# A change to a kernel

A Trainium2 kernel in raw Bass. Each change is traced through the code before it is run; then its result is given, and at the end why.

## The inputs

From the reference program:

~~~python
D_MODEL = 1024
BATCH = 1
SEQ = 512
DEPTH = 2
DEC_BATCH = 8
DEC_SEQ = 1
PAST_LEN = 2048
PAGE_SIZE = 128
N_A_LAYERS = DEPTH // 2
N_B_LAYERS = DEPTH - N_A_LAYERS
D_FF = 2816
HG_HEADS = 8
HG_DK = D_MODEL // HG_HEADS
HG_DV = D_MODEL // HG_HEADS
HG_CHUNK = 64
MLA_HEADS = 8
QK_NOPE = 128
QK_ROPE = 64
V_HEAD = 128
KV_RANK = 256
Q_RANK = 384
ROPE_THETA = 10000.0
Q_BLOCK = 128
EPS = 1e-6
SM_SCALE = (QK_NOPE + QK_ROPE) ** -0.5
kernel_name = 'hgrn2_mla_yoco_macaron_step'
_drawn_inputs = setup_inputs
def setup_inputs(seed: int = 0) -> dict:
    key = jax.random.key(seed)
    ks = iter(jax.random.split(key, 40))
    D = D_MODEL
    n_pages = PAST_LEN // PAGE_SIZE
    n_pool = (DEC_BATCH * n_pages * 5) // 4
    def nrm(shape, scale):
        return scale * jax.random.normal(next(ks), shape, jnp.float32)
    def gain(shape):
        return 1.0 + nrm(shape, 0.02)
    page_table = jax.random.permutation(next(ks), n_pool)[: DEC_BATCH * n_pages]
    page_table = page_table.reshape(DEC_BATCH, n_pages).astype(jnp.int32)
    return {
        'x_prompt': nrm((BATCH, SEQ, D), 1.0),
        'x_sample': nrm((DEC_BATCH, DEC_SEQ, D), 1.0),
        'c_prompt': nrm((BATCH, D), 1.0),
        'c_sample': nrm((DEC_BATCH, D), 1.0),
        'state_hgrn': nrm((N_A_LAYERS, DEC_BATCH, HG_HEADS, HG_DK, HG_DV), 0.5),
        'cache_ckv': nrm((n_pool, PAGE_SIZE, KV_RANK), 1.0),
        'cache_krope': nrm((n_pool, PAGE_SIZE, QK_ROPE), 1.0),
        'page_table': page_table,
        'w_ada': nrm((DEPTH, D, 9 * D), 0.5 * D ** -0.5),
        'b_ada': nrm((DEPTH, 9 * D), 0.02),
        'g_norm': gain((DEPTH, 3, D)),
        'w_ffn_gu': nrm((DEPTH, 2, D, 2 * D_FF), D ** -0.5),
        'w_ffn_down': nrm((DEPTH, 2, D_FF, D), D_FF ** -0.5),
        'hg_w_in': nrm((N_A_LAYERS, D, 4 * D), D ** -0.5),
        'hg_lb': nrm((N_A_LAYERS + 1, D), 0.5),
        'hg_g_out': gain((N_A_LAYERS, D)),
        'hg_w_out': nrm((N_A_LAYERS, D, D), D ** -0.5),
        'kv_w_ada': nrm((D, 2 * D), 0.5 * D ** -0.5),
        'kv_b_ada': nrm((2 * D,), 0.02),
        'kv_g_norm': gain((D,)),
        'kv_w_down': nrm((D, KV_RANK + QK_ROPE), D ** -0.5),
        'kv_g_latent': gain((KV_RANK,)),
        'kv_w_uk': nrm((KV_RANK, MLA_HEADS, QK_NOPE), KV_RANK ** -0.5),
        'kv_w_uv': nrm((KV_RANK, MLA_HEADS, V_HEAD), KV_RANK ** -0.5),
        'q_w_down': nrm((N_B_LAYERS, D, Q_RANK), D ** -0.5),
        'q_g_norm': gain((N_B_LAYERS, Q_RANK)),
        'q_w_up': nrm((N_B_LAYERS, Q_RANK, MLA_HEADS, QK_NOPE + QK_ROPE), Q_RANK ** -0.5),
        'attn_w_out': nrm((N_B_LAYERS, MLA_HEADS * V_HEAD, D), (MLA_HEADS * V_HEAD) ** -0.5),
        'g_final': gain((D,)),
    }
def setup_inputs(seed=0):
    import zlib
    import numpy as np
    out = dict(_drawn_inputs(seed))
    spreads = {}
    factors = {'cache_ckv': 5.157,
     'cache_krope': 8.0,
     'g_norm': 3.114,
     'hg_g_out': 8.0,
     'kv_g_norm': 8.438,
     'kv_g_latent': 8.012,
     'q_g_norm': 8.0,
     'g_final': 2.732,
     'kv_b_ada': 2.759}
    for name, (base, spread) in spreads.items():
        noise = np.random.default_rng([zlib.crc32(name.encode()), seed]).standard_normal(out[name].shape)
        drawn = base * np.exp(spread * noise) if base else spread * noise
        out[name] = __import__('jax').numpy.asarray(drawn.astype(out[name].dtype))
    for name, factor in factors.items():
        out[name] = (out[name] * factor).astype(out[name].dtype)
    return out
~~~

## The kernel

This version passes the check below. Parts that the changes do not touch are left out, as marked.

~~~python
from contextlib import ExitStack, contextmanager
import concourse.bass as bass
from concourse import mybir
F32 = mybir.dt.float32
F32R = mybir.dt.float32r
U32 = mybir.dt.uint32
I32 = mybir.dt.int32
ALU = mybir.AluOpType
ACT = mybir.ActivationFunctionType
AX_X = mybir.AxisListType.X
P = 128
D = 1024
KD = D // P
NP = 512
NS = 8
NT = NP + NS
HT = NT // 2
# ... lines 18 to 23 left out
RK = KV // P
RQ = 384
QK = RQ // P
ROPE = 64
# ... lines 28 to 30 left out
SEQS = 1 + NS
# ... lines 32 to 37 left out
ADA_W = 256
ADA_L = 9 * D // ADA_W
C_L0, C_KV, C_L1 = 0, 72, 88
NMOD = 160
# ... lines 42 to 44 left out
K_ID, K_ROT, K_CAUS, K_COMB, K_NEW, K_END = 0, 128, 256, 384, 400, 464
# ... lines 46 to 61 left out
    def add(self, key, by=1):
        self.n[key] = self.n.get(key, 0) + by
    def at(self, key, extra=0, times=1):
        v = self.n.get(key, 0) * times + extra
        if self.i is not None and self.per.get(key, 0):
            return self.i * (self.per[key] * times) + v
        return v
# ... lines 69 to 74 left out
        before = dict(self.n)
# ... lines 76 to 84 left out
def hgrn_events(project):
    t = (lambda a, n: [("tiles", a, n)]) if project else (lambda a, n: [])
    ada = (lambda j: [("ada", j, 0)]) if project else (lambda j: [])
    comb = (lambda j: [("comb", j, 0)]) if project else (lambda j: [])
    g = lambda kind, j=0: [(kind, j, 0)]
    return (g("vt") + t(0, 3) + g("level", 0) + t(3, 3) + g("level", 1) + t(6, 3) + g("level", 2) + t(9, 3)
            + g("level", 3) + t(12, 2) + g("outer", 0) + t(14, 2) + ada(0) + g("level", 4) + t(16, 2) + comb(0)
            + g("level", 5) + t(18, 2) + g("outer", 1) + t(20, 2) + g("level", 6) + t(22, 2) + g("level", 7)
# ... lines 93 to 99 stand in the diff
    with ctx:
        at = [(nc.sbuf_base + 63) // 64 * 64]
        def place(name, shape, dt=F32, where=None):
            words = 1
            for s in shape[1:]:
                words *= s
            off = at[0] if where is None else where
            if where is None:
                at[0] += (4 * words + 63) // 64 * 64
            return nc.alloc_sbuf_tensor_at(name, list(shape), dt, offset=off)
# ... lines 110 to 118 left out
        def sem(name):
            return ctx.enter_context(nc.semaphore(name))
        x = place("x", [P, KD, NT])
        hn_hi = place("hn_hi", [P, KD, NT], F32R)
        hn_lo = place("hn_lo", [P, KD, NT], F32R)
# ... lines 124 to 126 left out
        mods = place("mods", [P, NMOD, SEQS])
        bias = place("bias", [P, NMOD])
        vec = place("vec", [P, NVEC])
        amod = place("amod", [P, KD, SEQS])
# ... lines 131 to 136 left out
        comb = cst[0:2 * SEQS, K_COMB:K_COMB + SEQS]
        newmask = cst[0:H, K_NEW:K_NEW + 64]
        ident_r = place("ident_r", [P, P], F32R)
        ones = place("ones", [P, P])
        eps = place("eps", [P, 1])
# ... lines 142 to 147 stand in the diff
        lmask = place("lmask", [P, 8, P], U32, tabs)
        lat = at[0]
        ck_hi = place("ck_hi", [P, RK, NT], F32R)
        ck_lo = place("ck_lo", [P, RK, NT], F32R)
        kr2 = place("kr2", [P, NT])
# ... lines 153 to 158 left out
        sq = place("sq", [P, 2, NT])
        root = place("root", [P, NT])
        rstd = place("rstd", [P, NT])
        tn = place("tn", [P, 2, NT])
        tt = place("tt", [P, 2, NT])
# ... lines 164 to 198 left out
        pair = [ps[:, 2 * b:2 * b + 2, 0:HT] for b in range(3)]
        def two(ap):
            return ap.rearrange("p (h n) -> p h n", h=2)
# ... lines 202 to 208 left out
        slot_used = sem("slot_multiplied")
# ... lines 210 to 215 left out
        x_placed = sem("x_placed")
        rows_copied = sem("ada_rows_copied")
# ... lines 218 to 223 stand in the diff
        tn_done = sem("normed_chunk")
        aff_done = sem("modulated_chunk")
        hn_done = sem("hn_chunk_split")
        gate_done = sem("gate_chunk_multiplied")
        gate_read = sem("gate_chunk_read")
        up_read = sem("up_chunk_read")
        hid_done = sem("hidden_chunk_split")
        res_done = sem("residual_chunk_multiplied")
        x_upd = sem("x_chunk_updated")
        proj_mid = sem("first_chunk_of_slot_multiplied")
# ... lines 234 to 249 left out
        z_read = sem("latent_chunk_read")
        z_done = sem("latent_chunk_multiplied")
# ... lines 252 to 306 left out
        def _(sp):
# ... lines 308 to 338 left out
            def ffn(l, j, ada=None):
                for m0, mn, kn in ((0, MFA, MFA // 2), (MFA, MFB, MFB // 2)):
                    if ada is not None:
                        view, first = ada
# ... lines 343 to 415 left out
        def _(pool):
# ... lines 417 to 485 left out
        def _(pe):
            T = Tally()
            def split():
                pe.wait_ge(split_done, T.at("slot", 1))
            def slabs(kn, width):
                b = T.n.get("slot", 0) % RAW
                return (w_hi[:, b, 0:kn * width].rearrange("p (k n) -> p k n", k=kn),
                        w_lo[b][:, 0:kn * width].rearrange("p (k n) -> p k n", k=kn))
            def tile(out, wh, wl, xh, xl, start, stop):
                for t in range(2):
                    c = slice(t * HT, (t + 1) * HT)
                    pe.matmul(out[:, t, :], wh, xh[:, c], start=start, stop=False)
                    pe.matmul(out[:, t, :], wh, xl[:, c], start=False, stop=False)
                    mm = pe.matmul(out[:, t, :], wl, xh[:, c], start=False, stop=stop)
                return mm
            def chunk(out, hi, lo, col, xh, xl, kn, fresh=False):
                for k in range(kn):
                    if fresh:
                        pe.wait_ge(hn_done, T.at("hn", k + 1))
                    mm = tile(out, hi[:, k, col:col + P], lo[:, k, col:col + P], xh[:, k, :], xl[:, k, :],
                              k == 0, k == kn - 1)
                return mm
            def ada():
                hi, lo = slabs(KD, ADA_W)
# ... lines 510 to 540 left out
            def sum_squares(n, out=2):
                for c in range(n):
                    pe.wait_ge(sq_done, T.at("sq", c + 1))
                    for t in range(2):
                        mm = pe.matmul(pair[out][:, t, :], ones[:], sq[:, c % 2, t * HT:(t + 1) * HT],
                                       start=(c == 0), stop=(c == n - 1))
# ... lines 547 to 563 stand in the diff
                with T.loop(pe, 2, {"slot": 4, "res": 4}):
                    for q in range(2):
                        for s in range(2):
                            hi, lo = slabs(kn, 256)
                            split()
                            for m in range(2):
                                if s == 0:
                                    pe.wait_ge(x_upd, T.at("res", m + 1))
                                for k in range(kn):
                                    c = slice(m * P, (m + 1) * P)
                                    mm = tile(pair[m], hi[:, k, c], lo[:, k, c], hid_hi[:, s * kn + k, :],
                                              hid_lo[:, s * kn + k, :], s == 0 and k == 0, s == 1 and k == kn - 1)
                                if s == 1 and m == 0:
                                    mm.then_inc(res_done, 1)
                            mm.then_inc(slot_used, 1)
                            T.add("slot")
                        T.add("res", 2)
            def ffn(with_ada):
                for half, mn in ((0, MFA), (1, MFB)):
                    pe.wait_ge(x_upd, T.at("res", 2))
# ... lines 584 to 599 left out
                    down(mn // 2)
                if with_ada:
                    ada_comb()
            def out_projection(fresh):
# ... lines 604 to 615 stand in the diff
                def att():
                    b = T.n.get("att", 0) % 2
                    pe.wait_ge(att_read[b], T.at(f"att{b}", 1))
                    T.add("att")
# ... lines 620 to 626 stand in the diff
                            if k == 0:
                                if c == 0:
                                    split()
                                    if not first:
                                        pe.wait_ge(i_read, T.at("proj"))
                                elif c == 1:
                                    if not first:
                                        pe.wait_ge(g_read, T.at("proj"))
                                elif c == 2:
                                    split()
# ... lines 637 to 644 stand in the diff
                            if k == 7:
                                mm.then_inc(slot_used if c % 2 else proj_mid, 1)
                                if c % 2:
# ... lines 648 to 655 stand in the diff
                        ada_comb()
                    elif kind == "vt":
# ... lines 658 to 710 left out
            def hgrn_norm():
# ... lines 712 to 724 left out
                pe.wait_ge(root_done, T.at("root"))
# ... lines 726 to 733 left out
            for c in range(KD):
                if c >= 4:
                    pe.wait_ge(x_placed, c - 3)
# ... lines 737 to 740 left out
                mm = pe.transpose(ps[:, 7, c * NS:(c + 1) * NS], xs[:, c * P:(c + 1) * P], ident[0:NS, 0:NS])
            mm.then_inc(x_t, 1)
# ... lines 743 to 751 stand in the diff
                for q in range(2):
                    hgrn_step(hgrn_events(True), q, False)
            hgrn_step(hgrn_events(True), 0, False)
# ... lines 755 to 768 stand in the diff
            pe.wait_ge(z_read, 1)
            chunk(pair[0], hi, lo, 0, hn_hi, hn_lo, KD).then_inc(slot_used, 1)
            T.add("slot")
            pe.wait_ge(z_read, 2)
            sum_squares(RK, 1)
            pe.wait_ge(z_read, 3)
            for t in range(2):
                mm = pe.matmul(pair[0][:, t, :], rot, zr[:, t * HT:(t + 1) * HT], start=True, stop=True)
            mm.then_inc(z_done, 1)
            pe.wait_ge(lat_done, 1)
            pe.wait_ge(rope_done, 1)
            for t in range(5):
                b = 6 + t % 2
                if t >= 2:
                    pe.wait_ge(nat_read, t - 1)
                s, n = (slice(t * P, (t + 1) * P), P) if t < 4 else (slice(NP, NT), NS)
# ... lines 785 to 803 stand in the diff
            pe.wait_ge(lat_done, 2)
            for hp in range(4):
                hi, lo = slabs(QK, 384)
                split()
                if hp:
                    pe.wait_ge(o_read, 2 * hp - 1)
                chunk(pair[0], hi, lo, 0, qc_hi, qc_lo, QK).then_inc(q_done, 1)
                if hp:
                    pe.wait_ge(o_read, 2 * hp)
                chunk(pair[1], hi, lo, P, qc_hi, qc_lo, QK).then_inc(q_done, 1)
                pe.wait_ge(q_copied, 6 * hp + 1)
                chunk(pair[0], hi, lo, 2 * P, qc_hi, qc_lo, QK).then_inc(slot_used, 1)
# ... lines 816 to 820 left out
                hi, lo = slabs(RK, 256)
# ... lines 822 to 853 left out
                hi, lo = slabs(RK, 256)
# ... lines 855 to 956 left out
            hi, lo = slabs(RK, D)
            for h in range(H):
                o = ps[:, 0, h * NS:(h + 1) * NS]
                for r in range(RK):
                    wh, wl = hi[:, r, h * P:(h + 1) * P], lo[:, r, h * P:(h + 1) * P]
                    pe.matmul(o, wh, ol_hi[:, r, :, h], start=(r == 0), stop=False)
                    pe.matmul(o, wh, ol_lo[:, r, :, h], start=False, stop=False)
                    mm = pe.matmul(o, wl, ol_hi[:, r, :, h], start=False, stop=(r == 1))
            mm.then_inc(slot_used, 1)
# ... lines 966 to 974 stand in the diff
                for half in range(2):
                    w = 2 * t + half
# ... lines 977 to 982 left out
        def _(act):
# ... lines 984 to 1014 left out
            def squares(n, source):
                for c in range(n):
                    src = source(c)
                    if T.n.get("sq", 0) + c >= 2:
                        act.wait_ge(stats_done, T.at("sq", c - 1))
                    act.activation(sq[:, c % 2, :], src, ACT.Square).then_inc(sq_done, 1)
                T.add("sq", n)
            def take_root(n, out=2):
# ... lines 1023 to 1045 stand in the diff
                split_hi()
                act.wait_ge(gate_done, T.at("up", 1))
                if T.n.get("up", 0) >= 2:
                    act.wait_ge(up_read, T.at("up"))
                act.activation(two(sg[:, T.n.get("up", 0) % 2, :]), pair[0], ACT.Silu).then_inc(gate_read, 1)
                T.add("up")
                T.add("slot")
            def ffn(with_ada):
                for half, mn in ((0, MFA), (1, MFB)):
# ... lines 1055 to 1059 left out
                    if with_ada:
                        with T.loop(act, (mn - 4) // 2, {"slot": 4, "split": 4, "up": 2, "ada": 2}):
                            for q in range(2):
                                hidden()
                                ada()
# ... lines 1065 to 1078 stand in the diff
                    b = T.n.get("att", 0) % 2
                    T.add("att")
# ... lines 1081 to 1087 stand in the diff
                            if not j < 8 * (c + 1) <= j + n:
                                continue
                            if c == 0:
                                act.wait_ge(proj_mid, T.at("proj", 1, 2))
                                act.activation(two(sgq[:]), pair[0], ACT.Sigmoid).then_inc(act_part, 1)
                            elif c == 1:
                                act.wait_ge(slot_used, T.at("slot", 1))
                                act.activation(two(s1[:]), pair[1], ACT.Sigmoid)
                                act.activation(two(s2[:]), pair[1], ACT.Sigmoid, scale=-1.0).then_inc(f_read, 1)
                                T.add("slot")
                            elif c == 2:
                                act.wait_ge(proj_mid, T.at("proj", 2, 2))
                                act.activation(two(vv[:, 1 - q, :]), pair[0], ACT.Copy).then_inc(i_read, 1)
                            else:
                                act.wait_ge(slot_used, T.at("slot", 1))
                                act.activation(two(sgg[:]), pair[1], ACT.Sigmoid).then_inc(act_part, 1)
# ... lines 1104 to 1107 left out
                    elif kind == "vt":
                        src, done, count, read = att()
                        act.wait_ge(done, count)
                        act.activation(vn[:].rearrange("p c k -> p (c k)"), src, ACT.Copy).then_inc(read, 1)
                    elif kind == "kt":
                        src, done, count, read = att()
                        act.wait_ge(done, count)
                        act.activation(kn_n[:].rearrange("p c k -> p (c k)"), src, ACT.Copy).then_inc(read, 1)
                    elif kind == "outer":
                        src, done, count, read = att()
# ... lines 1118 to 1123 left out
                    elif kind == "out":
                        src, done, count, read = att()
                        act.wait_ge(done, count)
                        act.activation(og[:, bass.ds(h, 1), 0:NP], src.unsqueeze(1), ACT.Copy).then_inc(read, 1)
                    elif kind == "outs":
                        src, done, count, read = att()
# ... lines 1130 to 1137 left out
            def hgrn_norm():
                act.wait_ge(att_read[0], T.at("att0", 1))
                act.wait_ge(att_read[1], T.at("att1", 1))
                for h in range(H + 1):
# ... lines 1142 to 1148 left out
                    if h >= 1:
                        g = h - 1
                        act.wait_ge(stats_done, T.at("sq", 0 if h == H else -1))
                        if g >= 2:
                            act.wait_ge(hn_done, T.at("hnd", g - 1))
                        act.activation(two(tt[:, g % 2, :]), pair[g % 2], ACT.Sqrt, scale=1.0 / P, bias=eps[:, 0:1]
                                       ).then_inc(root_done, 1)
# ... lines 1156 to 1165 left out
            act.activation(scf[:].rearrange("p k s -> p (k s)"), ps[:, 4, 0:KD * SEQS], ACT.Silu).then_inc(start_c, 1)
            act.activation(vec[:], ps[:, 5, 0:NVEC], ACT.Copy).then_inc(start_c, 1)
            act.activation(bias[:, 0:C_L1], ps[:, 5, 128:128 + C_L1], ACT.Copy).then_inc(start_c, 1)
            act.activation(bias[:, C_L1:NMOD], ps[:, 5, 256:256 + NMOD - C_L1], ACT.Copy).then_inc(start_c, 1)
            act.wait_ge(low_ready, 1)
            act.activation(low[:, 1, :], low[:, 0, :], ACT.Sigmoid, scale=-1.0).then_inc(low_done, 1)
# ... lines 1172 to 1178 stand in the diff
            per = {"slot": 8, "split": 8, "ada": 4, "proj": 2, "att": 30, "att0": 15, "att1": 15, "head": 2}
            with T.loop(act, 3, per) as i:
# ... lines 1181 to 1190 left out
            act.wait_ge(z_done, 1)
            act.activation(two(z[:, 0, :]), pair[0], ACT.Copy).then_inc(z_read, 1)
            act.wait_ge(slot_used, T.at("slot", 1))
            act.activation(two(z[:, 1, :]), pair[1], ACT.Copy).then_inc(z_read, 1)
            T.add("slot")
            split_hi()
            act.wait_ge(slot_used, T.at("slot", 1))
            act.activation(two(zr[:]), pair[0], ACT.Copy).then_inc(z_read, 1)
            T.add("slot")
            act.wait_ge(z_read, 2)
            squares(RK, lambda c: z[:, c, :])
            take_root(RK, 1)
            for t in range(5):
                act.wait_ge(nat_t, t + 1)
                if t in (2, 3):
                    act.wait_ge(nat_out[t % 2], 32)
# ... lines 1207 to 1212 stand in the diff
            split_hi()
            act.wait_ge(z_done, 3)
            act.activation(two(qz[:, 0, :]), pair[0], ACT.Copy).then_inc(z_read, 1)
            act.wait_ge(slot_used, T.at("slot", 1))
            act.activation(two(qz[:, 1, :]), pair[1], ACT.Copy).then_inc(z_read, 1)
            T.add("slot")
            split_hi()
            act.wait_ge(slot_used, T.at("slot", 1))
            act.activation(two(qz[:, 2, :]), pair[0], ACT.Copy).then_inc(z_read, 1)
            T.add("slot")
            act.wait_ge(z_read, 6)
# ... lines 1224 to 1230 left out
            for hp in range(4):
# ... lines 1232 to 1246 left out
                src, done, count, read = att()
# ... lines 1248 to 1257 left out
                for u in range(9):
                    if u < 8:
                        w = 8 * hp + u
                        n = (u % 4 + 1) * P
                        src, done, count, read = att()
# ... lines 1263 to 1297 left out
                    T.add("seq")
            T.add("slot")
# ... lines 1300 to 1307 stand in the diff
                if t in (2, 3) and half == 0:
                    act.wait_ge(y_out[t % 2], 16)
                n = P if t < 4 else NS
                dst = ynat[:, t % 2, half * 512:(half + 1) * 512] if t < 4 else yns[:, half * 512:(half + 1) * 512]
                act.activation(dst, ps[0:n, 4 + w % 4, :], ACT.Copy).then_inc(y_copied, 1)
        @block.vector
        def _(dve):
            T = Tally()
            def link(ins):
                ins.then_inc(chain, 1)
                T.add("chain")
                dve.wait_ge(chain, T.at("chain"))
            def split_lo():
# ... lines 1321 to 1324 left out
                dve.wait_ge(hi_done, T.at("split", 1))
# ... lines 1326 to 1338 left out
            def ada_run(first, n):
# ... lines 1340 to 1342 left out
                if full:
                    with T.loop(dve, full, {"slot": 4, "split": 4, "comb": 4}) as i:
                        for j in range(4):
                            ada(i * 8 + 2 * (first + 4 + j))
                for j in range(4 + 4 * full, n):
                    ada(2 * (first + j))
            def split_act(src, hi, lo, done=None):
                link(dve.tensor_copy(hi, src))
# ... lines 1351 to 1356 stand in the diff
                                         vec[:, gain:gain + KD].unsqueeze(2).broadcast_to([P, KD, SEQS]), ALU.add, ALU.mult)
                if gate_base is not None:
                    if T.n.get("res", 0):
# ... lines 1360 to 1382 stand in the diff
                if col is not None:
                    add_mods(col)
                dve.wait_ge(slot_used, T.at("slot", 1))
                dve.wait_ge(gate_read, T.at("up", 2))
                if T.n.get("up", 0):
                    dve.wait_ge(hid_done, T.at("up"))
                dve.tensor_tensor(two(hf[:]), pair[1], two(sg[:, T.n.get("up", 0) % 2, :]), ALU.mult).then_inc(up_read, 1)
                dve.wait_ge(up_read, T.at("up", 2))
# ... lines 1391 to 1393 left out
            def residual(c, m):
                if m == 0:
                    dve.wait_ge(res_done, T.at("res", 1))
                else:
                    dve.wait_ge(slot_used, T.at("slot", 1))
                xc = x[:, bass.ds(c, 1), :]
                g0 = gate[:, bass.ds(c * SEQS, 1)]
                link(dve.tensor_tensor(t9[:, m, 0:NS], pair[m][:, 1, HT - NS:HT], gate[:, bass.ds(c * SEQS + 1, NS)],
                                       ALU.mult))
                for lo, hi, t in ((0, HT, 0), (HT, NP, 1)):
                    dve.scalar_tensor_tensor(xc[:, :, lo:hi], pair[m][:, t, 0:hi - lo].unsqueeze(1), g0,
# ... lines 1405 to 1417 stand in the diff
                done = 0
                def with_ada(m):
# ... lines 1420 to 1422 left out
                for half, mn in ((0, MFA), (1, MFB)):
# ... lines 1424 to 1426 left out
                    else:
# ... lines 1428 to 1434 left out
                                T.add("slot")
                        done += mn - 4
# ... lines 1437 to 1443 stand in the diff
                for s in range(4):
# ... lines 1445 to 1450 stand in the diff
                def att():
                    b = T.n.get("att", 0) % 2
                    T.add("att")
# ... lines 1454 to 1460 stand in the diff
                            if not j < 8 * (c + 1) <= j + n:
                                continue
                            if c == 0:
                                dve.wait_ge(act_part, T.at("proj", 1, 2))
                                dve.tensor_tensor(two(qs[:, 1 - q, :]), pair[0], two(sgq[:]), ALU.mult).then_inc(q_read, 1)
                            elif c == 1:
# ... lines 1467 to 1469 left out
                                dve.tensor_scalar(kk[:, 1 - q, :], s2[:], ub, None, ALU.mult).then_inc(fk_done, 1)
                                T.add("slot")
                            elif c == 3:
                                dve.wait_ge(act_part, T.at("proj", 2, 2))
                                dve.tensor_tensor(gg[:, bass.ds(hnext, 1), :].rearrange("p a (h n) -> p (a h) n", h=2),
                                                  pair[1], two(sgg[:]), ALU.mult).then_inc(g_read, 1)
# ... lines 1476 to 1482 left out
                    elif kind == "level":
                        src, done, count, read = att()
# ... lines 1485 to 1505 left out
                    elif kind == "state":
                        src, done, count, read = att()
# ... lines 1508 to 1510 left out
                        for c in range(1, 4):
                            ins = dve.scalar_tensor_tensor(st[:, c, :], st[:, c - 1, :], tot[:, NP - 8 + c:NP - 7 + c],
# ... lines 1513 to 1518 left out
                    elif kind == "outer":
                        src, done, count, read = att()
# ... lines 1521 to 1524 left out
                        for b in range(4):
                            t = 4 * j + b
                            ins = dve.scalar_tensor_tensor(ss[:, q, t, :], ss[:, q, t, :], fg[:, q, NP + t:NP + t + 1],
# ... lines 1528 to 1572 left out
            dve.tensor_tensor(sc18[:, :, SEQS:], scv, sc18[:, :, 0:SEQS], ALU.subtract).then_inc(sc_done, 1)
# ... lines 1574 to 1576 left out
            for c in range(KD):
                dve.wait_ge(x_t, c + 1)
                dve.tensor_copy(x[:, c, 0:NP], ps[:, c % 4, :]).then_inc(x_placed, 1)
            dve.wait_ge(x_t, KD + 1)
            dve.tensor_copy(x[:, :, NP:NT], ps[:, 7, 0:KD * NS].rearrange("p (c s) -> p c s", c=KD)).then_inc(x_placed, 1)
# ... lines 1582 to 1587 stand in the diff
            hgrn_step(project_events(), 1, None, 0, (C_KV, C_L1))
            per = {"slot": 8, "split": 8, "comb": 4, "proj": 2, "att": 30, "att0": 15, "att1": 15, "head": 2,
# ... lines 1590 to 1609 left out
            dve.tensor_copy(cnew[:], z[:, 0:RK, NP:NT]).then_inc(lat_done, 1)
            dve.wait_ge(s_tab, 32)
            cos, sin = cossin[:, 0, :], cossin[:, 1, :]
            dve.wait_ge(z_read, 3)
            dve.tensor_tensor(kr2[:], zr[:], cos, ALU.mult)
# ... lines 1615 to 1620 stand in the diff
            ffn()
            norm(C_L1 + 24, V_NORM + 32, C_L1 + 40, 1.0)
# ... lines 1623 to 1628 left out
            dve.memset(t9[:, 1, 0:1], 0.0).then_inc(lat_done, 1)
# ... lines 1630 to 1634 left out
            for hp in range(4):
# ... lines 1636 to 1643 left out
                for s in range(2):
                    rp = slice(s * ROPE, (s + 1) * ROPE)
                    ins = dve.tensor_tensor(qr[rp, s, :], qr[rp, s, :], tn_m[rp, :], ALU.add)
# ... lines 1647 to 1650 left out
                src, done, count, read = att()
# ... lines 1652 to 1659 left out
                for u in range(9):
                    if u < 8:
                        w = 8 * hp + u
                        t = u % 4
                        src, done, count, read = att()
# ... lines 1665 to 1688 left out
            with T.loop(dve, NS // 2, per) as i:
                for q in range(2):
# ... lines 1691 to 1703 left out
                    dve.tensor_scalar(smx[:, 1:2], smx[:, 0:1], -SM_SCALE, None, ALU.mult).then_inc(smax_done, 1)
# ... lines 1705 to 1707 left out
                    dve.tensor_scalar(ol[:], ps[0:H, 3, 0:KV], smx[:, 3:4], None, ALU.mult).then_inc(ol_done, 1)
# ... lines 1709 to 1715 left out
            dve.wait_ge(slot_used, T.at("slot", 1))
            T.add("slot")
            heads = ps[:, 0, 0:H * NS].rearrange("p (h s) -> p h s", h=H)
            link(dve.tensor_copy(hn_hi[:, :, NP:NT], heads))
            dve.tensor_tensor(hn_lo[:, :, NP:NT], heads, hn_hi[:, :, NP:NT], ALU.subtract).then_inc(os_split, 1)
# ... lines 1721 to 1727 stand in the diff
                                         ALU.mult, ALU.mult).then_inc(y_done, 1)
_INS = ["x_prompt", "x_sample", "c_prompt", "c_sample", "state_hgrn", "cache_ckv", "cache_krope", "page_table", "w_ada",
# ... lines 1730 to 1734 left out
def _tables():
# ... lines 1736 to 1738 left out
    half = ROPE // 2
    for base in (0, ROPE):
# ... lines 1741 to 1774 left out
~~~

## The check

Each version is built for the chip and then run in the instruction-level simulator with its race detector on. The run must end, and the outputs must be finite and agree with the reference within bounds. A version can fail by a data race, a semaphore race, a deadlock, NaN or inf, wrong values, a read of memory that it has not written, or a refusal by the build. The simulator fills memory that was never written with NaN and refuses most reads of bytes that still belong to an earlier tile. The race detector takes semaphore waits and drains, with what follows from them, as order. Queue order serves between TensorE's matmuls and transposes, except in the row-tile case below; on another engine it does not order a compute instruction's write after an earlier compute instruction's read, whatever the distance. It also counts as data races, when nothing orders them, two engines on one PSUM bank and 32-partition quadrant, reads included; two matmuls from different row tiles of one tiling mode into one bank and quadrant; and two Pool instructions in which different Q7 cores both read or both write the same 16 partitions, the cores being counted from each operand's start partition. A wait on an engine's compute instruction covers its earlier compute instructions. Most reads of SBUF or PSUM bytes last written under another tensor's name are refused, padding included.

## Change 1, to the kernel above

~~~diff
--- before.py
+++ after.py
@@ -93,7 +93,7 @@
             + t(24, 2) + g("kt") + t(26, 2) + g("state") + t(28, 2) + g("out") + t(30, 2) + ada(1)
             + g("outs") + comb(1))
 def project_events():
-    return [("tiles", 0, 16), ("ada", 0, 0), ("tiles", 16, 8), ("comb", 0, 0), ("tiles", 24, 8), ("ada", 1, 0),
+    return [("fresh", 0, 16), ("ada", 0, 0), ("tiles", 16, 8), ("comb", 0, 0), ("tiles", 24, 8), ("ada", 1, 0),
             ("comb", 1, 0)]
 def build(nc, a, y_prompt, y_sample, st_prompt, st_sample, ckv_prompt, kr_prompt, ckv_sample, kr_sample):
     ctx = ExitStack()
@@ -142,6 +142,7 @@
         low = place("low", [P, 2, H])
         rows = place("rows", [2 * SEQS, ADA_W])
         t9 = place("t9", [P, 2, SEQS])
+        ts = place("ts", [P, KD, NS])
         pt_sb = place("pt_sb", [1, NS * NPG], I32)
         tabs = at[0]
         cossin = place("cossin", [P, 2, NT])
@@ -218,6 +219,10 @@
         comb_done = sem("ada_rows_combined")
         mods_added = sem("mods_added")
         chain = sem("vector_step")
+        xsq_done = sem("x_squares_made")
+        xsq_added = sem("x_squares_added")
+        x_stats = sem("x_squares_summed")
+        x_root = sem("x_root_taken")
         sq_done = sem("squares_made")
         stats_done = sem("squares_summed")
         root_done = sem("root_taken")
@@ -547,17 +552,39 @@
                     mm.then_inc(stats_done, 1)
                 T.add("sq", n)
                 T.add("root")
+            def x_squares():
+                pe.wait_ge(xsq_added, T.at("xn", KD, KD))
+                for t in range(2):
+                    mm = pe.matmul(pair[2][:, t, :], ones[:], rstd[:, t * HT:(t + 1) * HT], start=True, stop=True)
+                mm.then_inc(x_stats, 1)
+                T.add("xn")
+            def fresh_pair(hi, lo):
+                for k in range(KD):
+                    pe.wait_ge(hn_done, T.at("hn", k + 1))
+                    ends = []
+                    for m in range(2):
+                        c = slice(m * P, (m + 1) * P)
+                        ends.append(tile(pair[m], hi[:, k, c], lo[:, k, c], hn_hi[:, k, :], hn_lo[:, k, :], k == 0,
+                                         k == KD - 1))
+                T.add("hn", KD)
+                return ends
             def hidden(fresh=False, combine=False):
                 hi, lo = slabs(KD, 2 * P)
                 split()
                 pe.wait_ge(gate_read, T.at("up", 1))
-                chunk(pair[0], hi, lo, 0, hn_hi, hn_lo, KD, fresh).then_inc(gate_done, 1)
+                if fresh:
+                    pe.wait_ge(up_read, T.at("up", 1))
+                    gate_end, up_end = fresh_pair(hi, lo)
+                    gate_end.then_inc(gate_done, 1)
+                    up_end.then_inc(slot_used, 1)
+                    T.add("up")
+                    T.add("slot")
+                    return
+                chunk(pair[0], hi, lo, 0, hn_hi, hn_lo, KD).then_inc(gate_done, 1)
                 if combine:
                     ada_comb()
                 pe.wait_ge(up_read, T.at("up", 1))
                 chunk(pair[1], hi, lo, P, hn_hi, hn_lo, KD).then_inc(slot_used, 1)
-                if fresh:
-                    T.add("hn", KD)
                 T.add("up")
                 T.add("slot")
             def down(kn):
@@ -604,12 +631,16 @@
                 for s in range(4):
                     hi, lo = slabs(KD, 256)
                     split()
+                    if fresh and s == 0:
+                        pe.wait_ge(x_upd, T.at("res", 2))
+                        ends = fresh_pair(hi, lo)
                     for m in range(2):
-                        pe.wait_ge(x_upd, T.at("res", m + 1))
-                        mm = chunk(pair[m], hi, lo, m * P, hn_hi, hn_lo, KD, fresh and s == 0 and m == 0)
+                        if fresh and s == 0:
+                            mm = ends[m]
+                        else:
+                            pe.wait_ge(x_upd, T.at("res", m + 1))
+                            mm = chunk(pair[m], hi, lo, m * P, hn_hi, hn_lo, KD)
                         mm.then_inc(slot_used if m else res_done, 1)
-                        if fresh and s == 0 and m == 0:
-                            T.add("hn", KD)
                     T.add("slot")
                     T.add("res", 2)
             def hgrn_step(events, q, first):
@@ -620,7 +651,13 @@
                     T.add(f"att{b}")
                     return ps[:, 4 + b, :], att_done[b]
                 for kind, j, n in events:
-                    if kind == "tiles":
+                    if kind == "fresh":
+                        split()
+                        i_end, f_end = fresh_pair(*slabs(KD, 2 * P))
+                        i_end.then_inc(proj_mid, 1)
+                        f_end.then_inc(slot_used, 1)
+                        T.add("slot")
+                    elif kind == "tiles":
                         for idx in range(j, j + n):
                             c, k = divmod(idx, KD)
                             hi, lo = slabs(KD, 2 * P)
@@ -637,8 +674,6 @@
                                     pe.wait_ge(q_read, T.at("proj", 1))
                                 else:
                                     pe.wait_ge(f_read, T.at("proj", 1))
-                            if first and c == 0:
-                                pe.wait_ge(hn_done, T.at("hn", k + 1))
                             col = (c % 2) * P
                             mm = tile(pair[c % 2], hi[:, k, col:col + P], lo[:, k, col:col + P], hn_hi[:, k, :],
                                       hn_lo[:, k, :], k == 0, k == 7)
@@ -648,8 +683,6 @@
                                     T.add("slot")
                                 if c == 3:
                                     T.add("proj")
-                                if first and c == 0:
-                                    T.add("hn", KD)
                     elif kind == "ada":
                         ada()
                     elif kind == "comb":
@@ -743,9 +776,9 @@
             pe.wait_ge(x_placed, KD + 1)
             pe.wait_ge(sc_done, 1)
             ada_run(ADA_FIRST)
-            sum_squares(KD)
+            x_squares()
             ffn(True)
-            sum_squares(KD)
+            x_squares()
             hgrn_step(project_events(), 1, True)
             per = {"slot": 8, "ada": 4, "comb": 4, "proj": 2, "att": 30, "att0": 15, "att1": 15, "level": 16, "head": 2}
             with T.loop(pe, 3, per):
@@ -755,14 +788,14 @@
             hgrn_step(hgrn_events(False), 1, False)
             hgrn_norm()
             out_projection(True)
-            sum_squares(KD)
+            x_squares()
             ffn(True)
-            sum_squares(KD)
+            x_squares()
             hi, lo = slabs(KD, 256)
             split()
-            for m in range(2):
-                chunk(pair[m], hi, lo, m * P, hn_hi, hn_lo, KD, m == 0).then_inc(slot_used if m else z_done, 1)
-            T.add("hn", KD)
+            z_end, slot_end = fresh_pair(hi, lo)
+            z_end.then_inc(z_done, 1)
+            slot_end.then_inc(slot_used, 1)
             T.add("slot")
             hi, lo = slabs(KD, P)
             split()
@@ -785,19 +818,19 @@
                 for r in range(RK):
                     pe.transpose(ps[0:n, b, r * P:(r + 1) * P], z[:, r, s], ident)
                 pe.transpose(ps[0:n, b, KV:KV + ROPE], kr2[0:ROPE, s], ident[0:ROPE, 0:ROPE]).then_inc(nat_t, 1)
-            sum_squares(KD)
+            x_squares()
             ffn(False)
-            sum_squares(KD)
+            x_squares()
             for s, n in ((0, 2), (1, 1)):
                 hi, lo = slabs(KD, 256 if s == 0 else P)
                 split()
-                for m in range(n):
-                    if s:
-                        pe.wait_ge(z_read, 4)
-                    mm = chunk(pair[m], hi, lo, m * P, hn_hi, hn_lo, KD, s == 0 and m == 0)
-                    mm.then_inc(slot_used if m == n - 1 else z_done, 1)
-                    if s == 0 and m == 0:
-                        T.add("hn", KD)
+                if s == 0:
+                    z_end, slot_end = fresh_pair(hi, lo)
+                    z_end.then_inc(z_done, 1)
+                else:
+                    pe.wait_ge(z_read, 4)
+                    slot_end = chunk(pair[0], hi, lo, 0, hn_hi, hn_lo, KD)
+                slot_end.then_inc(slot_used, 1)
                 T.add("slot")
             pe.wait_ge(z_read, 5)
             sum_squares(QK, 1)
@@ -966,9 +999,9 @@
             T.add("slot")
             pe.wait_ge(os_split, 1)
             out_projection(False)
-            sum_squares(KD)
+            x_squares()
             ffn(False)
-            sum_squares(KD)
+            x_squares()
             pe.wait_ge(y_done, KD)
             for t in range(5):
                 s, n = (slice(t * P, (t + 1) * P), P) if t < 4 else (slice(NP, NT), NS)
@@ -1023,23 +1056,27 @@
                 act.wait_ge(stats_done, T.at("sq"))
                 act.activation(two(root[:]), pair[out], ACT.Sqrt, scale=1.0 / (n * P), bias=eps[:, 0:1]
                                ).then_inc(root_done, 1)
-            def x_chunk(first):
-                def source(c):
-                    if first:
-                        act.wait_ge(x_placed, KD + 1)
-                    else:
-                        act.wait_ge(x_upd, T.at("res", 3 + c - KD))
-                    return x[:, c, :]
-                return source
-            def norm(base, first=False):
-                squares(KD, x_chunk(first))
-                take_root(KD)
+            def x_square(c, wait=None):
+                if wait is not None:
+                    act.wait_ge(*wait)
+                if T.n.get("xn", 0) or c >= 2:
+                    act.wait_ge(xsq_added, T.at("xn", c - 1, KD))
+                act.activation(sq[:, c % 2, :], x[:, c, :], ACT.Square).then_inc(xsq_done, 1)
+            def updated(c):
+                return x_upd, T.at("res", 3 + c)
+            def x_root_of():
+                act.wait_ge(x_stats, T.at("xn", 1))
+                act.activation(two(root[:]), pair[2], ACT.Sqrt, scale=1.0 / D, bias=eps[:, 0:1]).then_inc(x_root, 1)
+                T.add("xn")
+            def norm(base):
+                x_root_of()
                 for c in range(KD):
                     act.wait_ge(tn_done, T.at("hn", c + 1))
                     if c >= 2:
                         act.wait_ge(hn_done, T.at("hnd", c - 1))
-                    act.activation(tt[:, c % 2, 0:NP], tn[:, c % 2, 0:NP], ACT.Identity, scale=amod[:, c, 0:1],
-                                   bias=mods[:, base + c, 0:1]).then_inc(aff_done, 1)
+                    mod = dict(scale=amod[:, c, 0:1], bias=mods[:, base + c, 0:1])
+                    act.activation(tt[:, c % 2, 0:NP], tn[:, c % 2, 0:NP], ACT.Identity, **mod)
+                    act.activation(hn_hi[:, c, 0:NP], tn[:, c % 2, 0:NP], ACT.Identity, **mod).then_inc(aff_done, 1)
                 T.add("hn", KD)
                 T.add("hnd", KD)
             def hidden():
@@ -1065,14 +1102,19 @@
                         for m in range(2):
                             hidden()
                             ada()
-                    for _ in range(8):
+                    for c in range(KD):
                         split_hi()
                         T.add("slot")
-                T.add("res", 2 * KD)
+                        if half and c % 2:
+                            x_square(c - 1, updated(c - 1))
+                            x_square(c, updated(c))
+                    T.add("res", KD)
             def out_projection():
-                for _ in range(4):
+                for c in range(0, KD, 2):
                     split_hi()
                     T.add("slot")
+                    x_square(c, updated(c))
+                    x_square(c + 1, updated(c + 1))
                 T.add("res", KD)
             def hgrn_step(events, q, h):
                 def att():
@@ -1081,7 +1123,7 @@
                     T.add(f"att{b}")
                     return ps[:, 4 + b, :], att_done[b], T.at(f"att{b}"), att_read[b]
                 for kind, j, n in events:
-                    if kind == "tiles":
+                    if kind in ("tiles", "fresh"):
                         if j % 16 == 0:
                             split_hi()
                         for c in range(4):
@@ -1172,7 +1214,9 @@
             act.wait_ge(low_done, 1)
             act.activation(low[:, 0, :], low[:, 0, :], ACT.Sigmoid).then_inc(low_done, 1)
             ada_run(ADA_FIRST)
-            norm(C_L0, True)
+            for c in range(KD):
+                x_square(c, (x_placed, KD + 1))
+            norm(C_L0)
             ffn(True)
             norm(C_L0 + 24)
             hgrn_step(project_events(), 1, 0)
@@ -1207,6 +1251,8 @@
                 n = P if t < 4 else NS
                 dst = nat[:, t % 2, :] if t < 4 else ckn[:]
                 act.activation(dst, ps[0:n, 6 + t % 2, 0:KV + ROPE], ACT.Copy).then_inc(nat_read, 1)
+            for c in range(KD):
+                x_square(c)
             norm(C_L1)
             ffn(False)
             norm(C_L1 + 24)
@@ -1300,8 +1346,7 @@
             out_projection()
             norm(C_L1 + 48)
             ffn(False)
-            squares(KD, x_chunk(False))
-            take_root(KD)
+            x_root_of()
             for w in range(10):
                 t, half = divmod(w, 2)
                 act.wait_ge(y_t, w + 1)
@@ -1351,6 +1396,14 @@
                 ins = dve.tensor_tensor(lo, src, hi, ALU.subtract)
                 if done is not None:
                     ins.then_inc(done, 1)
+            def add_square(c):
+                dve.wait_ge(xsq_done, T.at("xn", c + 1, KD))
+                if c == 0:
+                    return
+                if c >= 2:
+                    dve.wait_ge(xsq_added, T.at("xn", c, KD))
+                first = sq[:, 0, :] if c == 1 else rstd[:]
+                dve.tensor_tensor(rstd[:], first, sq[:, c % 2, :], ALU.add).then_inc(xsq_added, 2 if c == 1 else 1)
             def norm(base, gain, gate_base, factor):
                 dve.wait_ge(mods_added, T.at("comb"))
                 dve.scalar_tensor_tensor(amod[:], mods[:, base + KD:base + 2 * KD, :], 1.0,
@@ -1360,23 +1413,25 @@
                         dve.wait_ge(x_upd, T.at("res", 2, 2))
                     dve.tensor_scalar(gate[:], mods[:, gate_base:gate_base + KD, :].rearrange("p c s -> p (c s)"),
                                       factor, None, ALU.mult)
-                dve.wait_ge(root_done, T.at("root", 1))
-                T.add("root")
+                add_square(KD - 1)
+                T.add("xn")
+                dve.wait_ge(x_root, T.at("xn"))
                 link(dve.reciprocal(rstd[:], root[:]))
-                def finish(c):
-                    b = c % 2
-                    dve.wait_ge(tn_done, T.at("hn", c + 1))
-                    link(dve.tensor_tensor(t9[:, 0, 0:NS], tn[:, b, NP:NT], amod[:, c, 1:SEQS], ALU.mult))
-                    link(dve.tensor_tensor(tt[:, b, NP:NT], t9[:, 0, 0:NS], mods[:, base + c, 1:SEQS], ALU.add))
-                    dve.wait_ge(aff_done, T.at("hn", c + 1))
-                    split_act(tt[:, b, :], hn_hi[:, c, :], hn_lo[:, c, :], hn_done)
                 for c in range(KD + 1):
                     if c < KD:
                         if c >= 2:
                             dve.wait_ge(aff_done, T.at("hn", c - 1))
-                        dve.tensor_tensor(tn[:, c % 2, :], x[:, c, :], rstd[:], ALU.mult).then_inc(tn_done, 1)
-                    if c:
-                        finish(c - 1)
+                        dve.tensor_tensor(tn[:, c % 2, 0:NP], x[:, c, 0:NP], rstd[:, 0:NP], ALU.mult).then_inc(tn_done, 1)
+                    if c == 0:
+                        link(dve.tensor_tensor(ts[:], x[:, :, NP:NT], rstd[:, NP:NT].unsqueeze(1).broadcast_to([P, KD, NS]),
+                                               ALU.mult))
+                        link(dve.tensor_tensor(ts[:], ts[:], amod[:, :, 1:SEQS], ALU.mult))
+                        link(dve.tensor_tensor(ts[:], ts[:], mods[:, base:base + KD, 1:SEQS], ALU.add))
+                        split_act(ts[:], hn_hi[:, :, NP:NT], hn_lo[:, :, NP:NT])
+                    else:
+                        dve.wait_ge(aff_done, T.at("hn", c))
+                        dve.tensor_tensor(hn_lo[:, c - 1, 0:NP], tt[:, (c - 1) % 2, 0:NP], hn_hi[:, c - 1, 0:NP],
+                                          ALU.subtract).then_inc(hn_done, 1)
                 T.add("hn", KD)
             def hidden(m, col=None):
                 split_lo()
@@ -1405,13 +1460,15 @@
                                              xc[:, :, lo:hi], ALU.mult, ALU.add)
                 dve.tensor_tensor(xc[:, :, NP:NT], xc[:, :, NP:NT], t9[:, m, 0:NS].unsqueeze(1), ALU.add
                                   ).then_inc(x_upd, 1)
-            def down():
+            def down(squares):
                 for c in range(0, KD, 2):
                     split_lo()
                     T.add("slot")
                     split_lo()
                     for m in range(2):
                         residual(c + m, m)
+                        if squares and c + m >= 2:
+                            add_square(c + m - 1)
                     T.add("slot")
                     T.add("res")
             def ffn(col=None):
@@ -1437,7 +1494,7 @@
                         for m in range(mn - 2, mn):
                             with_ada(m)
                             done += 1
-                    down()
+                    down(half == 1)
                 if col is not None:
                     add_mods(col + 2 * (done - 1))
             def out_projection():
@@ -1445,6 +1502,8 @@
                     split_lo()
                     for m in range(2):
                         residual(2 * s + m, m)
+                        if 2 * s + m >= 2:
+                            add_square(2 * s + m - 1)
                     T.add("slot")
                     T.add("res")
             def hgrn_step(events, q, h, hnext, ada_cols):
@@ -1454,7 +1513,7 @@
                     T.add(f"att{b}")
                     return ps[:, 4 + b, :], att_done[b], T.at(f"att{b}"), att_read[b]
                 for kind, j, n in events:
-                    if kind == "tiles":
+                    if kind in ("tiles", "fresh"):
                         if j % 16 == 0:
                             split_lo()
                         for c in range(4):
@@ -1582,6 +1641,8 @@
             dve.wait_ge(start_c, 4)
             dve.wait_ge(s_tab, 16)
             ada_run(0, ADA_FIRST)
+            for c in range(1, KD - 1):
+                add_square(c)
             norm(C_L0, V_NORM, C_L0 + 16, 0.5)
             ffn(C_L0 + 2 * ADA_FIRST)
             norm(C_L0 + 24, V_NORM + 8, C_L0 + 40, 1.0)
@@ -1615,6 +1676,8 @@
             dve.wait_ge(z_done, 2)
             link(dve.tensor_tensor(two(tn[:, 0, :]), pair[0], two(sin), ALU.mult))
             dve.tensor_tensor(kr2[:], kr2[:], tn[:, 0, :], ALU.add).then_inc(rope_done, 1)
+            for c in range(1, KD - 1):
+                add_square(c)
             norm(C_L1, V_NORM + 24, C_L1 + 16, 0.5)
             for j in range(2):
                 dve.wait_ge(nat_out[j], 64)
@@ -1721,7 +1784,8 @@
             out_projection()
             norm(C_L1 + 48, V_NORM + 40, C_L1 + 64, 0.5)
             ffn()
-            dve.wait_ge(root_done, T.at("root", 1))
+            add_square(KD - 1)
+            dve.wait_ge(x_root, T.at("xn", 1))
             link(dve.reciprocal(rstd[:], root[:]))
             for c in range(KD):
                 dve.scalar_tensor_tensor(yt[:, c, :], x[:, c, :], vec[:, V_FINAL + c:V_FINAL + c + 1], rstd[:],
~~~

### Trace

1. Hunks in order.
   - `project_events`: the first event becomes `("fresh", 0, 16)`.
   - New `ts` [P,8,8] fp32, 256 B per partition. New semaphores `xsq_done`, `xsq_added`, `x_stats`, `x_root`.
   - TensorE: `x_squares` (one ones-matmul per half on `rstd`, into pair[2], banks 4-5); `fresh_pair` (banks 0-3 interleaved over k), used in `hidden`, `out_projection`, the "fresh" event, and the z and qz projections.
   - ScalarE: `x_square` into `sq`, `x_root_of`, a second Identity straight into `hn_hi`; `res` is added per half.
   - VectorE: `add_square` accumulating in `rstd`; norm rewritten, sample columns through `ts`; `down(squares)`.

2. Counts of the new chain. `add_square(1)` increments `xsq_added` by 2, chunks 2..7 by 1 each: 8 per norm, which matches `T.at("xn", KD, KD)`. Chunk 0 is never passed to `add_square`, but chunk 1 waits `xsq_done` >= 8·xn+2, which covers it. In `down(True)`, residual 2..7 adds 1..6, and norm adds 7. The first norm and C_L1 run `range(1, KD - 1)`, again 1..6.

3. Are the two `sq` slots overwritten early? `x_square(c)` waits `xsq_added` >= 8·xn+c-1. At c=2 that is 1, first met by the jump to 2, after slots 0 and 1 were read. At c=7 it is 6, reached by the add of chunk 5, the previous user of slot 1. For the next norm, c=0 needs 8·xn-1 (chunk 6 added) and c=1 needs 8·xn. All these increments come from VectorE in order, so no wait has two possible sources.

4. `sq` is shared with `squares` (latent and query norms), which waits only on `stats_done`. ScalarE has already passed `act.wait_ge(x_stats, ...)`, and TensorE's `pe.wait_ge(xsq_added, ...)` precedes that increment, so every VectorE read is finished. The other way round, `take_root` waits for all `stats_done` before later `x_square` writes.

5. `rstd` now carries the running sum. Read after write: `add_square(c)` for c>=2 waits `xsq_added` >= 8·xn+c, exactly the previous add's count. Could the c=1 write overtake earlier VectorE reads of `rstd` in norm? The reads made `tn_done`, ScalarE's `aff_done` follows it, and VectorE waits `aff_done` up to chunk 7. The `ts` read is linked. After the latent norm, `link(dve.tensor_tensor(two(tn[:, 0, :])...` comes later on the same queue and covers earlier instructions. TensorE's read ends before `x_stats`, then `x_root`, then the reciprocal.

6. Deadlock in the last `down`. ScalarE makes two splits, then waits for x chunks 0 and 1. VectorE splits the same two and does residual 0 and 1 with no add. Middle trip, c=4: ScalarE's `x_square(4)` needs `xsq_added` 3, given by `add_square(2)`, which followed residual 3. VectorE does residual 4, then `add_square(3)`, needing `x_square(3)`, which needed only 2. Last: `x_square(7)` needs 6, given by `add_square(5)` after residual 6. TensorE needs only slots 2p and 2p+1 for pair p, so ScalarE's pause starves nobody. `out_projection` has the same order.

7. `updated(c)` is `T.at("res", 3 + c)`. Old: after adding 16, 3+c-8, giving R+11+c. New: R+8 in the second half, giving R+11+c. For `out_projection` both give R+3+c.

8. Norm body. ScalarE writes `hn_hi[:, c, 0:NP]`; do older matmuls still read it? `x_stats` is on a later TensorE instruction, and matmuls complete in program order. VectorE reads `tt` and `hn_hi` after `aff_done`, which sits on the second Identity and covers the first. The `tt` slot is reused after `hn_done` of chunk c-2, and `tn` after `aff_done` of c-2. Sample columns: three linked steps on `ts`, a linked copy, then a subtract before the first `hn_done`; that later increment covers it for TensorE. `ts` is written before it is read, and shapes [P,8,8] agree, with a step-0 middle dim as in the existing gain broadcast.

9. `fresh_pair` opens pair[1] at k=0, earlier than before. Who might still read banks 2-3?
   - In ffn, `pe.wait_ge(up_read, ...)` now stands ahead.
   - After a `down`, `hn_done` 1 follows VectorE's residual reads.
   - In `out_projection(True)`, hgrn_norm's Sqrt reads pair[g % 2]; `pe.wait_ge(root_done, T.at("root"))` stands at function level in hgrn_norm, whose other lines are left out, and `x_upd` res+2 is waited.
   Groups lie in separate banks, so the accumulation bits (cleared per bank and quadrant, as the Trainium skill's PSUM page states) do not disturb each other. `ends` holds the k=7 pair on return.

10. Is a combine lost, since fresh returns before `ada_comb()`? The printed structure defers each combine to a later hidden and closes with one at the end of ffn, so the first hidden has none pending. The call lines are left out.

11. "fresh" on ScalarE and VectorE takes j=0, n=16: c=0 (8) and c=1 (16), matching the `proj_mid` and `slot_used` increments. The `hn` tally moves into `fresh_pair`. Event use on other queues, if any, is left out.

12. pair[2] in `x_squares`: older readers of banks 4-5 are ScalarE Sqrt, start copies and attention reads. ScalarE's later Square feeds `xsq_done`, then `xsq_added`; hgrn_norm's `att_read` waits precede that. The summed value is sum over c then over partitions, scaled 1/D, which equals the old mean.

13. `root_done`, `stats_done` and `sq` tallies drop the x norms on all three engines alike. The unseen parts of hgrn_norm use the same tallies. Space grows 256 B; the full sum cannot be formed.

14. Forecast: no fault follows from the printed lines. The riskiest new access is `rstd` as accumulator, closed by `dve.wait_ge(xsq_added, T.at("xn", c, KD))` and the `aff_done` waits. What remains is in unseen lines.

Verdict before the run: it passes the check (chance of passing: 80 in 100).

### Result

The version passed the check.

## Why change 1 passed

A near version deadlocked:

~~~text
DeadlockException: Deadlock detected!
simulate(): machine quiescent with 43 timeline(s) still parked — deadlock:
  core 0 I-14455: parked on SemWait { wait: SyncWait { sync_type: semaphore, id: 106, ant_name: Some("weights_landed2"), wait_mode: sem_ge_imm, wait_value: Some(768), wait_reg: None }, receive_overhead_ns: 8 }
  core 0 I-16550: parked on SemWait { wait: SyncWait { sync_type: semaphore, id: 122, ant_name: Some("x_squares_made"), wait_mode: sem_ge_imm, wait_value: Some(10), wait_reg: None }, receive_overhead_ns: 11 }
[cut]
~~~

From that version to this one (the hunks that bear on the fault; 4 others are left out):

~~~diff
--- before.py
+++ after.py
@@ -1057,24 +1057,18 @@
                 act.activation(two(root[:]), pair[out], ACT.Sqrt, scale=1.0 / (n * P), bias=eps[:, 0:1]
                                ).then_inc(root_done, 1)
-            def x_chunk(first):
-                def source(c):
-                    if first:
-                        act.wait_ge(x_placed, KD + 1)
-                    else:
-                        act.wait_ge(x_upd, T.at("res", 3 + c - KD))
-                    return x[:, c, :]
-                return source
-            def x_squares(first=False):
-                source = x_chunk(first)
-                for c in range(KD):
-                    src = source(c)
-                    if T.n.get("xn", 0) or c >= 2:
-                        act.wait_ge(xsq_added, T.at("xn", c - 1, KD))
-                    act.activation(sq[:, c % 2, :], src, ACT.Square).then_inc(xsq_done, 1)
+            def x_square(c, wait=None):
+                if wait is not None:
+                    act.wait_ge(*wait)
+                if T.n.get("xn", 0) or c >= 2:
+                    act.wait_ge(xsq_added, T.at("xn", c - 1, KD))
+                act.activation(sq[:, c % 2, :], x[:, c, :], ACT.Square).then_inc(xsq_done, 1)
+            def updated(c):
+                return x_upd, T.at("res", 3 + c)
+            def x_root_of():
                 act.wait_ge(x_stats, T.at("xn", 1))
                 act.activation(two(root[:]), pair[2], ACT.Sqrt, scale=1.0 / D, bias=eps[:, 0:1]).then_inc(x_root, 1)
                 T.add("xn")
-            def norm(base, first=False):
-                x_squares(first)
+            def norm(base):
+                x_root_of()
                 for c in range(KD):
                     act.wait_ge(tn_done, T.at("hn", c + 1))
@@ -1109,12 +1103,17 @@
                             hidden()
                             ada()
-                    for _ in range(8):
+                    for c in range(KD):
                         split_hi()
                         T.add("slot")
-                T.add("res", 2 * KD)
+                        if half and c % 2:
+                            x_square(c - 1, updated(c - 1))
+                            x_square(c, updated(c))
+                    T.add("res", KD)
             def out_projection():
-                for _ in range(4):
+                for c in range(0, KD, 2):
                     split_hi()
                     T.add("slot")
+                    x_square(c, updated(c))
+                    x_square(c + 1, updated(c + 1))
                 T.add("res", KD)
             def hgrn_step(events, q, h):
@@ -1465,5 +1468,5 @@
                     for m in range(2):
                         residual(c + m, m)
-                        if c + m >= 2:
+                        if squares and c + m >= 2:
                             add_square(c + m - 1)
                     T.add("slot")
@@ -1492,5 +1495,5 @@
                             with_ada(m)
                             done += 1
-                    down()
+                    down(half == 1)
                 if col is not None:
                     add_mods(col + 2 * (done - 1))
~~~

The place most likely to break is the interlock between ScalarE and VectorE over the two `sq` slots. VectorE now calls `add_square(c + m - 1)` between residuals, and that waits on `xsq_done`. The increments must therefore come from ScalarE inside the same down projection. Here they do: `if half and c % 2:` issues `x_square(c - 1, ...)` and `x_square(c, ...)` after every second split, and `down(half == 1)` limits the adds to that half. `add_square(1)` follows residual 2 and needs two squares. ScalarE makes those after the first two splits, once residuals 0 and 1 have incremented `x_upd`.

In the near version ScalarE made its squares in `norm`, after all splits of both halves, while VectorE added in every down projection, `if c + m >= 2:`. The message shows a wait for `x_squares_made` at 10, which is 8·1+2: `add_square(1)` with one norm counted, likely in the first half's down projection of the first ffn. VectorE parks there, so its later `split_lo` calls stop. ScalarE, still ahead of its squares, likely stalls on a weight slot. The parked `weights_landed2` wait at 768 fits that, though its engine is not named. The deciding rule, that a wait must have its increment issued ahead of anything depending on that wait, comes from the code and the message.

On a chip. No chip run of this version is shown, and a pass in the simulator leaves that open.

The trace in hindsight. The forecast was right. Step 6 decided it, walking splits, squares, residuals and adds in order; step 2 supplied the counts of 8 per norm, and step 7 the `x_upd` targets, 3+c from a tally now advanced by 8 per half. Recounted: `add_square(7)` in norm waits `xsq_done` 8·xn+8, and `x_square(7)` waits `xsq_added` 8·xn+6, given by `add_square(5)`. One detail is false: step 8 likens the `ts` broadcast, `unsqueeze(1)` with step 0 in the middle dim, to the gain broadcast, which is `unsqueeze(2)` and has step 0 in its last dim; the verdict does not turn on it, and the pass shows that the form builds. Step 6 covered the half with squares; that the first half adds none rests on `down(half == 1)`, which it did not state. Steps 9 (part), 10, 11 and 13 rested on left-out lines; the pass settles those doubts for the simulator.

To carry over. When an engine's accumulation is moved into an earlier loop, check that the engine feeding it issues its part inside that same loop and the same half, before anything it needs back from the accumulating engine, and run the two-slot waits by hand.
